# A change to a kernel

A Trainium2 kernel in raw Bass. Each change is traced through the code before it is run; then its result is given, and at the end why.

## The inputs

From the reference program:

~~~python
D_MODEL = 1024
BATCH = 1
SEQ = 256
DEPTH = 1
HEAD_DIM = 64
GRID_W = 64
NA_HEADS = 8
NA_KH = 8
NA_KW = 16
DIL_CONFIGS = ((128, 1), (512, 4), (2048, 16))
DIL_HEADS_PER_GROUP = 4
DIL_HEADS = DIL_HEADS_PER_GROUP * len(DIL_CONFIGS)
DIL_QBLOCK = 64
ROT_DIM = HEAD_DIM // 4
ROPE_THETA = 500000.0
D_FF = -(-8 * D_MODEL // (3 * 256)) * 256
EPS = 1e-6
NEG_INF = -1e30
WA = NA_HEADS * HEAD_DIM
WB = DIL_HEADS * HEAD_DIM
WB_OUT = DIL_HEADS_PER_GROUP * HEAD_DIM
W_IN = 3 * WA + 3 * WB + 2 * D_MODEL
f32 = jnp.float32
DEPTH_2 = 2
D_FF_2 = 2816
CONV_K = 4
SSM_EXPAND = 2
SSM_INNER = SSM_EXPAND * D_MODEL
SSM_HEAD_DIM = 64
SSM_HEADS = SSM_INNER // SSM_HEAD_DIM
SSM_GROUPS = 4
SSM_STATE = 128
SSM_CONV_DIM = SSM_INNER + 2 * SSM_GROUPS * SSM_STATE
SSM_CHUNK = 128
DN_HEADS = 8
DN_HEAD_K = 128
DN_HEAD_V = 128
DN_K_DIM = DN_HEADS * DN_HEAD_K
DN_V_DIM = DN_HEADS * DN_HEAD_V
DN_CONV_DIM = 2 * DN_K_DIM + DN_V_DIM
DN_CHUNK = 64
IN_DIM = sum(IN_SPLIT_SIZES)
def setup_inputs(seed=0):
    out = dict(first_inputs(seed))
    for name, value in second_inputs(seed + 1).items():
        if name != "x":
            out[name + "_2"] = value
    return out
def setup_inputs(seed=0):
    import zlib
    import numpy as np
    out = dict(_drawn_inputs(seed))
    spreads = {}
    factors = {'g_norm1': 8.0,
     'b_gate': 8.0,
     'g_qa': 8.0,
     'g_ka': 8.0,
     'g_qb': 8.0,
     'g_kb': 8.0,
     'rpb': 8.0,
     'ffn1_norm_2': 4.05,
     'ssm_conv_b_2': 3.076,
     'ssm_norm_2': 19.801,
     'dn_norm_2': 30.022,
     'ffn2_norm_2': 5.681,
     'final_norm_2': 8.712,
     'g_norm2': 3.449}
    for name, (base, spread) in spreads.items():
        noise = np.random.default_rng([zlib.crc32(name.encode()), seed]).standard_normal(out[name].shape)
        drawn = base * np.exp(spread * noise) if base else spread * noise
        out[name] = __import__('jax').numpy.asarray(drawn.astype(out[name].dtype))
    for name, factor in factors.items():
        out[name] = (out[name] * factor).astype(out[name].dtype)
    return out
~~~

## The kernel

This version passes the check below. Parts that the changes do not touch are left out, as marked.

~~~python
import concourse.bass as bass
from concourse import mybir
from contextlib import ExitStack
import numpy as np
F32 = mybir.dt.float32
F32R = mybir.dt.float32r
ACT = mybir.ActivationFunctionType
ALU = mybir.AluOpType
AX = mybir.AxisListType
P = 128
S = 256
D = 1024
KT = D // P
HD = 64
# ... lines 15 to 23 left out
NA_HEADS, DIL_SLOTS, DIL_GROUPS = 8, 4, 3
# ... lines 25 to 27 left out
XBC_TILES, QKV_TILES, ZS_TILES, ZD_TILES = 24, 24, 16, 8
CONV_TILES = XBC_TILES + QKV_TILES
# ... lines 30 to 35 left out
PANEL = 2048
RING = 3
PARTS = 2
ROUND = 6
ADA_FIRST, ADA_PANELS = 8, 24
# ... lines 41 to 43 left out
FFN_PANELS = 3 * HID_PAIRS
# ... lines 45 to 47 left out
Q_LAYERS = Q_FFN0 + FFN_PANELS
L_CONV = CONV_TILES // 2
L_ZS, L_ZD, L_GATES = ZS_TILES // 2, ZD_TILES // 2, KT
L_WIDE = L_CONV + L_ZS + L_ZD + L_GATES
L_PROJ, L_WOUT = 12, 4
LQ_FFN1 = 0
LQ_WIDE = LQ_FFN1 + FFN_PANELS
LQ_PROJ = LQ_WIDE + L_WIDE
# ... lines 56 to 64 left out
    at, out = 0, {}
# ... lines 66 to 74 left out
LEVELS = 5
UNITS_DN = 4 * LEVELS
TURNS_DN = 4 + UNITS_DN
# ... lines 78 to 83 left out
PLAIN = range(20, 26)
# ... lines 85 to 89 left out
CONSTS, CONSTS_N = columns([("ident", P), ("cum128", P), ("floor128", P), ("halves", 2), ("ident2", HD), ("pairs", HD),
                            ("levels", LEVELS * HD), ("select", 3 * P)])
ROPES, ROPES_N = columns([("swap", P), ("cos", S), ("sin", S), ("dil", DIL_GROUPS * 2 * S)])
DVE_B1, DVE_LAYER = 256, 512
def build_program(nc, w_stream, ada_stream, x_tok, final_row, pack1, pack2, consts, ropes, na_bias, out_tok):
    with ExitStack() as ctx:
        def sb(name, shape):
            return ctx.enter_context(nc.sbuf_tensor(name, shape, F32))
        def sem(name):
            return ctx.enter_context(nc.semaphore(name))
        ARENA_N = CONV_TILES * S + 10752
        ARENA = sb("ARENA", [P, ARENA_N])
# ... lines 102 to 104 left out
        ring = sb("ring", [P, RING, PANEL])
        H = sb("H", [P, 2, D])
        SQ = sb("SQ", [P, KT * S])
        U = SQ[:, :].rearrange("p (t n) -> p t n", t=KT)
        OUT = SQ[:, :].rearrange("p (t n) -> p t n", t=2)
        def sb_part(name, shape):
            return ctx.enter_context(nc.sbuf_tensor(name, shape, F32R))
        HI, LO = sb_part("HI", [P, PARTS, PANEL]), sb_part("LO", [P, PARTS, PANEL])
        UH, UL = sb_part("UH", [P, KT, S]), sb_part("UL", [P, KT, S])
# ... lines 114 to 117 left out
        CON = sb("CON", [P, CONSTS_N])
# ... lines 119 to 125 left out
        XPAD = sb("XPAD", [P, 2, 2, S + 3])
# ... lines 127 to 139 left out
        BIAS = region(2 * NA_HEADS * S).rearrange("p (m e t n) -> p m e t n", e=2, t=2, n=S)
        ROP = region(ROPES_N)
        SC_AT = taken[0]
        SC = region(2 * 1536).rearrange("p (b n) -> p b n", b=2)
# ... lines 144 to 154 left out
        ADA1 = ARENA[:, 0:ADA_FIRST * PANEL].rearrange("p (b n) -> p b n", b=ADA_FIRST)
# ... lines 156 to 160 left out
        GS = sb("GS", [P, 24])
# ... lines 162 to 205 left out
        bank_pair = [ctx.enter_context(nc.psum_tensor(f"banks{i}", [P, 1024], F32))[:, :].rearrange("p (b n) -> p b n", b=2)
                     for i in range(4)]
        bank = [bank_pair[i // 2][:, i % 2, :] for i in range(8)]
        BLOCKS = [(b, w, j) for j in range(2) for b, w in ((0, 0), (1, 0), (0, 1), (1, 1))]
        def part64(i):
            return slice(HD * i, HD * i + HD)
        def at_block(group, j):
            return slice(P * group + HD * j, P * group + HD * j + HD)
        def inverses(g):
            return TI[:, g, :].rearrange("p (b n) -> p b n", b=2)[:, :, 0:P]
        def inverse_block(b, w, j, g):
            return TI[part64(b ^ w), g, 2 * P * b + HD * j:2 * P * b + HD * j + HD]
        def matrix_block(b, w, j, g):
            return TI[part64(b ^ w), g, 2 * P * b + P + HD * j:2 * P * b + P + HD * j + HD]
        def turned_block(b, w, j, g):
            return TT[part64(b), g, at_block(b ^ w, j)]
# ... lines 222 to 230 stand in the diff
        gu_done, hid_product, hid_turned, hidh_ready = (
# ... lines 232 to 234 left out
        down_done = sem("down_done")
# ... lines 236 to 241 stand in the diff
        out_stored = sem("out_stored")
# ... lines 243 to 245 left out
        rms_ready, nrstd_ready, diag_ready, turned_done, u_ready = (
            sem("rms_ready"), sem("nrstd_ready"), sem("diag_ready"), sem("turned_done"), sem("u_ready"))
        wide_free = sem("wide_free")
# ... lines 249 to 283 left out
        first_ready, turn_done, turn_ready = sem("first_ready"), sem("turn_done"), sem("turn_ready")
        inv_u_done, inv_u_ready, inv_v_done, inv_ready = (
# ... lines 286 to 293 left out
        def con(name):
            return CON[:, CONSTS[name][0]:CONSTS[name][1]]
# ... lines 296 to 301 left out
        def tiles(x, t):
            return x.rearrange("p (t n) -> p t n", t=t)
# ... lines 304 to 309 left out
        FILL_B1_NORM1, FILL_B1_MERGE, FILL_B1_NORM2, FILL_LAYER = 0, 1, 2, 3
        FIRST_BANKS, TURN_BANKS, TURN_BANKS_WOUT = (3, 0, 1, 2), (6, 0, 1, 2), (2, 3, 0, 1)
        DOWNS_B1, DOWNS_LAYER = 2 + 3, 3 + 2 + 3
        block = ctx.enter_context(nc.Block())
        @block.sync
# ... lines 315 to 327 stand in the diff
                    load(r * RING + s, s)
            sp.dma_start(FINAL, final_row).then_inc(final_loaded, 16)
            for j in range(4):
                b, t = j // 2, j % 2
                cols = slice(b * 512, b * 512 + 512)
                sp.wait_ge(out_ready, j + 1)
                sp.dma_start(out_tok[:, t, cols], OUT[:, t, cols]).then_inc(out_stored, 16)
            sp.wait_ge(out_stored, 64)
# ... lines 336 to 349 stand in the diff
                pool.wait_ge(hi_ready, 2 * (q + 1 + panels))
                nc.gpsimd.tensor_tensor(LO[:, q % PARTS, :], ring[:, q % RING, :], HI[:, q % PARTS, :].bitcast(F32),
                                        ALU.subtract).then_inc(lo_ready, 2)
            def split_half(q, h, panels):
                pool.wait_ge(lo_ready, 2 * (q + panels) + h)
                pool.wait_ge(hi_ready, 2 * (q + panels) + h + 1)
                at = slice(h * PANEL // 2, (h + 1) * PANEL // 2)
                nc.gpsimd.tensor_tensor(LO[:, q % PARTS, at], ring[:, q % RING, at], HI[:, q % PARTS, at].bitcast(F32),
                                        ALU.subtract).then_inc(lo_ready, 1)
            split(Q_FFN0 + 1)
            for l in range(LAYERS):
                pool.wait_ge(ul_ready, KT * (FILL_LAYER + 4 * l))
# ... lines 362 to 376 left out
                for g in range(GROUPS):
                    pool.wait_ge(xdt_ready, 8 * l + g + 1)
                    nc.gpsimd.tensor_tensor(tiles(XEND[:, g * 512:(g + 1) * 512], 8),
                                            tiles(XDT[:, 0, g * 512:(g + 1) * 512], 8),
                                            spread(END_A[:, 8 * g:8 * g + 8], HD), ALU.mult).then_inc(xend_ready, 1)
                for i in range(ROW_BUFFERS, 16):
                    pool.wait_ge(seg_ready, 16 * l + i - ROW_BUFFERS + 1)
                    if i - ROW_BUFFERS >= 8:
                        pool.wait_ge(row_exp_ready, 8 * l + i - ROW_BUFFERS - 7)
# ... lines 386 to 396 stand in the diff
                at = slice(h * PANEL // 2, (h + 1) * PANEL // 2)
                return tiles(HI[:, q % PARTS, at], 2), tiles(LO[:, q % PARTS, at], 2)
# ... lines 399 to 403 left out
            def both(parts, f):
                return f(parts[0]), f(parts[1])
            def u_parts(k):
                return UH[:, k, :], UL[:, k, :]
            def turn_rows(n, p, to):
# ... lines 409 to 414 left out
                mm.then_inc(turned_done, 1)
            def scaled_turns(d, banks):
                pe.wait_ge(diag_ready, d + 1)
                for p in range(KT // 2):
# ... lines 419 to 423 left out
                    mm.then_inc(turned_done, 1)
            def rows_product(out, left, right, at, start, stop):
                (lh, ll), (rh, rl) = left, right
# ... lines 427 to 433 stand in the diff
                    both_k = [(k, e) for k in (2 * pair, 2 * pair + 1) for e in range(2)]
                    def part(left, k, e, right, start, stop):
# ... lines 436 to 441 stand in the diff
                        part(low, k, e, UH, start=False, stop=False)
                    pe.wait_ge(ul_ready, KT * fill + 2 * pair + 2)
                    for k, e in both_k:
                        mm = part(high, k, e, UL, start=False, stop=(k == KT - 1))
                return mm
            def wide(w, q, rounds, par, fill=None):
                if fill is not None:
                    src = both(panel(q, rounds), lambda x: tiles(x, KT))
                    pe.wait_ge(wide_free, w + 1)
                    both_tiles((bank[4 + par],), src, fill).then_inc(panel_used, 2)
# ... lines 452 to 459 stand in the diff
                    mm = product(bank[4 + par][:, e * S:(e + 1) * S], both(src, lambda x: x[:, k, e * P:(e + 1) * P]),
                                 u_parts(k), start=(k == 0), stop=(k == KT - 1))
                if e == 1:
                    mm.then_inc(panel_used, 2)
            def plain_half(w, q, rounds, par, e):
                if e == 0:
                    pe.wait_ge(panel_loaded[q % RING], 16 * (q // RING + 1) + 16 * (ROUND // RING) * rounds)
                    pe.wait_ge(wide_free, w + 1)
                src = tiles(ring[:, q % RING, :], KT)
# ... lines 469 to 471 left out
                mm.then_inc(*((panel_used, 2) if e == 0 else (lo_ready, 2)))
# ... lines 473 to 477 left out
                return nc.tensor.matmul(out, column.to_broadcast([P, P]), con("ident"), start=True, stop=True)
            def ffn(f, q0, rounds, fill, turns=None):
# ... lines 480 to 518 left out
                def down(i, q, rr, par, first=False, turning=None):
                    pe.wait_ge(hidden_ready, done + i + 1)
                    for e in range(2):
# ... lines 522 to 529 left out
                        mm.then_inc(panel_used, 1)
                        if e == 0 and turning is not None:
                            turn_hidden(*turning)
                def last_down(i, q, rr, par):
                    pe.wait_ge(hidden_ready, done + i + 1)
                    halves = [half_panel(q, e, rr) for e in range(2)]
                    for b in range(2):
                        for t in range(2):
# ... lines 538 to 541 left out
                            mm.then_inc(*((down_done, 1) if 2 * b + t < 3 else (panel_used, 2)))
# ... lines 543 to 550 left out
                gate_up(10, q0 + 29, rounds, 4)
                down(9, q0 + 31, rounds, 1, turning=(10, 0))
# ... lines 553 to 559 stand in the diff
                    src = tiles(ADA2[:, n % 2, :], KT)
                if n == ADA_FIRST:
                    pe.wait_ge(ada_taken, 1)
                for k in range(KT):
                    group = slice(k % 4 * 32, k % 4 * 32 + 32)
                    mm = nc.tensor.matmul(bank[6][group, 0:S], CPAD[:, k, 31 - n:63 - n], src[:, k, :],
# ... lines 566 to 568 left out
            def ada_columns(batch):
                pe.wait_ge(ada_taken, batch + 1)
                for e in range(2):
                    mm = nc.tensor.matmul(bank[7 - batch][:, 256 + 32 * e:288 + 32 * e], ADA_SUM[:, e * P:(e + 1) * P],
                                          FOLD, start=True, stop=True)
# ... lines 574 to 580 stand in the diff
            ada_columns(0)
            def head_sums(pr):
# ... lines 583 to 590 left out
                    mm = nc.tensor.matmul(bank[0 if first else 7][32 * g:32 * g + 32, 0:S], HALVES[:, 30 - 2 * s:62 - 2 * s],
                                          SQ[:, sq:sq + S], start=(s == 0), stop=(s == (1 if first else 2)))
# ... lines 593 to 598 stand in the diff
                    pe.wait_ge(scored, NA_UNITS)
# ... lines 600 to 616 left out
            def b1_half(q, e):
# ... lines 618 to 620 left out
                src = both(panel(q), lambda x: tiles(x, KT))
# ... lines 622 to 631 left out
            def turn(u):
                if u < NA_UNITS:
                    pe.wait_ge(scaled_ready, u + 1)
                    src, at = SC[:, u % 2, :], (0, S)
                else:
                    d, g = (u - NA_UNITS) // DIL_GROUPS, (u - NA_UNITS) % DIL_GROUPS
                    pe.wait_ge(scaled_ready, NA_UNITS + d + 1)
                    src, at = SC[:, d % 2, :], (g * S, (DIL_GROUPS + g) * S)
# ... lines 640 to 682 left out
            def gate_rows(i, at):
# ... lines 684 to 686 left out
                    pe.wait_ge(gate_rows_ready, 2)
# ... lines 688 to 694 stand in the diff
                head_sums(q - 1)
                ada_rows(ADA_FIRST + q)
# ... lines 697 to 699 left out
            ada_rows(ADA_FIRST + 5)
# ... lines 701 to 758 left out
            for i in range(2):
                src = both(panel(Q_PROJ1 + i), lambda x: tiles(x, 4))
# ... lines 761 to 767 left out
            src = both(panel(Q_PROJ1 + 2), lambda x: tiles(x, 2))
# ... lines 769 to 794 left out
            with pe.Fori(0, LAYERS) as l:
                rounds = l * L_ROUNDS
                fill = FILL_LAYER + 4 * l
                w0 = WIDE0 + L_WIDE * l
# ... lines 799 to 846 left out
                    mm = nc.tensor.transpose(bank[7][:, g * P:(g + 1) * P], CONV[:, B_TILE + g, 0:P], con("ident"))
# ... lines 848 to 898 left out
                        mm = nc.tensor.matmul(bank[banks[g]][:, 0:S], con("ident")[own, 32 * g + c:32 * g + c + 1].to_broadcast([32, P]),
                                              rows[own, :], start=True, stop=True)
# ... lines 901 to 911 left out
                def qk_spread(c):
                    pe.wait_ge(qkr_ready, 2 * l + c // 2 + 1)
                    if c:
                        pe.wait_ge(qk_ready, 4 * l + c)
# ... lines 916 to 924 stand in the diff
                        group_sum((j - 3) // 2)
# ... lines 926 to 969 left out
                def first_turn(g):
# ... lines 971 to 977 left out
                    else:
                        pe.wait_ge(turn_ready, TURNS_DN * l + g - 1)
# ... lines 980 to 984 left out
                    for b, w, j in BLOCKS:
                        e = 2 * w + j
                        mm = nc.tensor.matmul(to[part64(b ^ w), b, P + HD * j:P + HD * j + HD], con("ident")[part64(b), part64(b)],
                                              MT[part64(b), g, e * P + HD * b:e * P + HD * b + HD], start=True, stop=True)
                    for w in range(2):
                        for j in range(2):
                            e = 2 * w + j
# ... lines 992 to 1031 stand in the diff
                                              con("ident")[part64(b ^ w), part64(b ^ w)], start=True, stop=True)
                    mm.then_inc(turn_done, 1)
                def last_u(g):
                    if g == 0:
                        pe.wait_ge(inv_ready, UNITS_DN * (l + 1) - 3)
                        pe.wait_ge(inv_u_ready, UNITS_DN * (l + 1))
                    elif g == 1:
                        pe.wait_ge(inv_ready, UNITS_DN * (l + 1))
# ... lines 1040 to 1047 left out
                def last_v(g):
                    pe.wait_ge(last_u_ready, 4 * l + g + 1)
                    if g < 2:
                        pe.wait_ge(turn_ready, TURNS_DN * (l + 1))
# ... lines 1052 to 1115 left out
                for g in range(4):
# ... lines 1117 to 1128 stand in the diff
                last_u(1)
# ... lines 1130 to 1166 left out
                for c in range(4):
# ... lines 1168 to 1173 left out
                    for half in range(2):
                        src = both(panel(Q_LAYERS + LQ_PROJ + 3 * c + half, rounds), lambda x: tiles(x, KT))
# ... lines 1176 to 1185 left out
                    src = both(panel(Q_LAYERS + LQ_PROJ + 3 * c + 2, rounds), lambda x: tiles(x, KT))
# ... lines 1187 to 1195 left out
        def _(act):
# ... lines 1197 to 1200 left out
            def split_half(q, h, rounds=0):
                act.wait_ge(panel_loaded[q % RING], 16 * (q // RING + 1) + 16 * (ROUND // RING) * rounds)
                if q >= PARTS:
                    act.wait_ge(panel_used, 2 * (q - PARTS + ROUND * rounds) + h + 1)
                at = slice(h * PANEL // 2, (h + 1) * PANEL // 2)
                nc.scalar.activation(HI[:, q % PARTS, at], ring[:, q % RING, at], ACT.Copy).then_inc(hi_ready, 1)
            def split(q, rounds=0):
                split_half(q, 0, rounds)
                split_half(q, 1, rounds)
            def fill_high(counter, before):
                for k in range(KT // 2):
                    act.wait_ge(counter, before(k))
                    nc.scalar.activation(UH[:, 2 * k:2 * k + 2, :], U[:, 2 * k:2 * k + 2, :],
                                         ACT.Copy).then_inc(uh_ready, 2)
# ... lines 1215 to 1295 left out
            load_root()
# ... lines 1297 to 1305 stand in the diff
                                     scale=1.0 / HD).then_inc(hrms_ready, 1)
            def panel_out(q):
                split(q + PARTS)
                kind, i = B1_ORDER[q]
                act.wait_ge(panel_used, 2 * (q + 1))
                if kind == "value":
                    nc.scalar.activation(VT[:, :, i * S:(i + 1) * S], tiles(bank[4 + q % 2][:, :], 2),
                                         ACT.Copy).then_inc(wide_free, 1)
# ... lines 1314 to 1317 left out
                nc.scalar.activation(PROJ[:, at:at + 2, :], tiles(bank[4 + q % 2][:, :], 2), ACT.Copy).then_inc(wide_free, 1)
                if kind == "head":
                    act.wait_ge(wide_free, q + 3)
# ... lines 1321 to 1404 left out
            with act.Fori(0, LAYERS) as l:
                used0 = Q_LAYERS + L_PANELS * l
                rounds = L_ROUNDS * l
                fill = FILL_LAYER + 4 * l
                def ahead(q):
                    split(Q_LAYERS + q + PARTS, rounds)
# ... lines 1411 to 1493 left out
                                         CONV[:, 4 * g:4 * g + 4, :], ACT.Square).then_inc(ysq_ready, 1)
# ... lines 1495 to 1504 stand in the diff
                        act.wait_ge(yg_ready, 8 * l + j - 1)
                    nc.scalar.activation(tiles(ZT[:, j % 2, :], 2), tiles(bank[4 + j % 2][:, :], 2),
                                         ACT.Silu).then_inc(wide_free, 1)
                    if j < SCAN_CONV // 2:
                        for i in range(2):
                            conv_silu(L_CONV - SCAN_CONV + 2 * j + i)
# ... lines 1511 to 1522 left out
                def late_gate(j):
                    q = LQ_WIDE + L_CONV + L_ZS + j
                    ahead(q)
                    act.wait_ge(panel_used, 2 * (used0 + q + 1))
# ... lines 1527 to 1542 left out
                def first_turned(g):
                    act.wait_ge(turn_done, TURNS_DN * l + g + 1)
                    pair = bank_pair[1 if g % 2 == 0 else 3]
# ... lines 1546 to 1655 left out
        def _(dve):
# ... lines 1657 to 1677 left out
            def split_half(q, h, rounds=0):
                dve.wait_ge(hi_ready, 2 * (q + ROUND * rounds) + h + 1)
                at = slice(h * PANEL // 2, (h + 1) * PANEL // 2)
                nc.vector.tensor_tensor(LO[:, q % PARTS, at], ring[:, q % RING, at], HI[:, q % PARTS, at].bitcast(F32),
                                        ALU.subtract).then_inc(lo_ready, 1)
            def split(q, rounds=0):
                dve.wait_ge(hi_ready, 2 * (q + 1 + ROUND * rounds))
                nc.vector.tensor_tensor(LO[:, q % PARTS, :], ring[:, q % RING, :], HI[:, q % PARTS, :].bitcast(F32),
                                        ALU.subtract).then_inc(lo_ready, 2)
# ... lines 1687 to 1700 left out
                    ins = nc.vector.tensor_scalar(DIAG[:, t, :], con("ident"), NRSTD[:, t:t + 1], None, ALU.mult)
# ... lines 1702 to 1718 left out
            def scaled_fill(n, fill, gain, shift=None, banks=TURN_BANKS):
                for p in range(KT // 2):
                    dve.wait_ge(turned_done, 4 * n + p + 1)
                    for e in range(2):
                        k = 2 * p + e
                        nc.vector.tensor_scalar(U[:, k, :], bank[banks[p]][:, e * S:(e + 1) * S], gain[:, k:k + 1],
                                                None if shift is None else shift[:, k:k + 1], ALU.mult,
                                                *(() if shift is None else (ALU.add,))).then_inc(u_ready, 1)
                    if p:
                        fill_low(fill, p - 1)
                fill_low(fill, KT // 2 - 1)
# ... lines 1730 to 1777 left out
            def residual(j, src, scale):
                b, t = j // 2, j % 2
                cols = slice(b * 512, b * 512 + 512)
                if isinstance(scale, float):
                    nc.vector.scalar_tensor_tensor(H[:, t, cols], src, scale, H[:, t, cols],
                                                   ALU.mult, ALU.add).then_inc(residual_ready, 1)
                    return
                need(step(nc.vector.tensor_tensor(RTMP[:, j % 2, :], src, scale[:, cols], ALU.mult)))
                nc.vector.tensor_tensor(H[:, t, cols], H[:, t, cols], RTMP[:, j % 2, :], ALU.add).then_inc(residual_ready, 1)
# ... lines 1787 to 1789 left out
            def ada_take(batch):
                dve.wait_ge(ada_rows_done, (ADA_FIRST, ADA_PANELS)[batch])
                nc.vector.tensor_copy(ADA_SUM[:, :], bank[6][:, 0:S]).then_inc(ada_taken, 1)
            def ada_copy(batch):
                dve.wait_ge(ada_done, batch + 1)
                n = (slice(0, ADA_FIRST), slice(ADA_FIRST, ADA_PANELS))[batch]
                nc.vector.tensor_tensor(mods[:, :, n], tiles(bank[7 - batch][:, 256:320], 2)[:, :, n], b_ada[:, :, n],
                                        ALU.add).then_inc(ada_copied, 1)
# ... lines 1798 to 1818 stand in the diff
                nc.vector.reciprocal(HROOT[:, :], HROOT[:, :]).then_inc(hrstd_ready, 1)
            gains = [GS[:, 16:17]] * 2 + [pk1("g_ka")] * 2 + [GS[:, 17:18]] * 3 + [pk1("g_kb")] * 3
            def head_norm(pr):
                dve.wait_ge(hspread_done, pr // 2 + 1)
                x = PROJ[:, 2 * pr:2 * pr + 2, :]
                nc.vector.scalar_tensor_tensor(x, x, gains[pr], bank_pair[pr % 2][:, :, 0:S],
                                               ALU.mult, ALU.mult).then_inc(hnorm_ready, 1)
            def rotate(pr):
# ... lines 1827 to 1831 left out
                nc.vector.tensor_tensor(x, x, tiles(SQ[:, pr % 4 * 512:pr % 4 * 512 + 512], 2), ALU.add).then_inc(heads_ready, 1)
# ... lines 1833 to 1840 left out
            def na_score(n):
# ... lines 1842 to 1846 left out
                for e in range(2):
                    add = nc.vector.tensor_tensor(SC[:, n % 2, e * S:(e + 1) * S], bank[e][:, 0:S],
# ... lines 1849 to 1852 left out
            def dil_score(d, g):
# ... lines 1854 to 1857 left out
                for e in range(2):
                    at = (e * DIL_GROUPS + g) * S
                    add = nc.vector.tensor_tensor(SC[:, d % 2, at:at + S], bank[e][:, 0:S],
# ... lines 1861 to 1969 left out
            with dve.Fori(0, LAYERS) as l:
# ... lines 1971 to 1974 left out
                fill = FILL_LAYER + 4 * l
                def ahead(q):
                    split(Q_LAYERS + q + PARTS, rounds)
# ... lines 1978 to 2016 left out
                def convolve(j, b):
                    steps = 16 + 192 * l + 8 * j
                    dve.wait_ge(wide_free, WIDE0 + L_WIDE * l + j + 3)
                    for tap in (3, 2, 1, 0):
                        for e2 in range(2):
                            acc, src = conv_out[:, j, e2 * S:(e2 + 1) * S], XPAD[:, b, e2, tap:tap + S]
# ... lines 2023 to 2029 left out
                def convolve_tile(j, b, e2):
# ... lines 2031 to 2033 left out
                    for n, tap in enumerate((2, 1, 0)):
                        src, wt = XPAD[:, b, e2, tap:tap + S], w3[:, j, 4 * e2 + tap:4 * e2 + tap + 1]
# ... lines 2036 to 2072 left out
                def scan_out(m):
# ... lines 2074 to 2076 left out
                    for e2 in range(4):
                        x_ = CONV[:, 4 * g + e2, tok]
                        ins = nc.vector.scalar_tensor_tensor(x_, x_, pk2("ssm_d", 4 * g + e2),
                                                             bank[2 + m % 2][:, e2 * P:(e2 + 1) * P], ALU.mult, ALU.add)
                    ins.then_inc(y_taken, 1)
                for i in range(16):
                    mix(i)
                    if i % 2 == 0 and i >= 2:
                        scan_out(i // 2 - 1)
# ... lines 2086 to 2095 stand in the diff
                    rms = GRMS[:, GROUP_SLOT[g], :]
                    need(step(nc.vector.reciprocal(rms, rms)))
# ... lines 2098 to 2110 left out
                def qk_norm(c):
                    dve.wait_ge(qkb_done, 4 * l + c + 1)
                    for g in range(4):
# ... lines 2114 to 2124 stand in the diff
                    nc.vector.tensor_tensor(x_, x_, tiles(ZT[:, j % 2, :], 2), ALU.mult).then_inc(yg_ready, 1)
                    if j in (3, 5):
# ... lines 2127 to 2129 left out
                ahead(LQ_WIDE + L_CONV + L_ZS - 1)
# ... lines 2131 to 2148 left out
                def first_inverse(g):
# ... lines 2150 to 2159 left out
                    nc.vector.tensor_tensor(x_, each(con("ident2"), 4), x_, ALU.subtract).then_inc(first_ready, 1)
# ... lines 2161 to 2168 left out
                def inverse_masked(n):
                    dve.wait_ge(inv_u_done, UNITS_DN * l + n + 1)
                    if n >= 2:
                        dve.wait_ge(inv_v_done, UNITS_DN * l + n - 1)
                    v = n // 4
                    mask = con("levels")[:, v * HD:(v + 1) * HD]
                    nc.vector.tensor_tensor(UB[:, n % 2, 0:2 * P].rearrange("p (r j n) -> p r j n", r=2, j=2),
                                            bank_pair[0][:, :, 0:P].rearrange("p r (j n) -> p r j n", j=2),
                                            mask.unsqueeze(1).unsqueeze(1).to_broadcast([P, 2, 2, HD]),
                                            ALU.mult).then_inc(inv_u_ready, 1)
                def inverse_update(n):
                    g = n % 4
                    dve.wait_ge(inv_v_done, UNITS_DN * l + n + 1)
                    if n >= 4:
# ... lines 2183 to 2189 stand in the diff
                                            spread(BETA[:, g // 2, 4 * (g % 2):4 * (g % 2) + 4], P), ALU.mult).then_inc(vn_ready, 1)
                def right_side(b):
                    dve.wait_ge(ks_done, 2 * l + b + 1)
                    for e in range(4):
                        at = slice(e * P, (e + 1) * P)
# ... lines 2195 to 2349 left out
    for at in (0, HD):
# ... lines 2351 to 2374 left out
    at = np.where(seen, row_off * (2 * NA_KW - 1) + col_off, flat.shape[1] - 1)
# ... lines 2376 to 2430 left out
~~~

## The check

Each version is built for the chip and then run in the instruction-level simulator with its race detector on. The run must end, and the outputs must be finite and agree with the reference within bounds. A version can fail by a data race, a semaphore race, a deadlock, NaN or inf, wrong values, a read of memory that it has not written, or a refusal by the build. The simulator fills memory that was never written with NaN and refuses most reads of bytes that still belong to an earlier tile. The race detector takes semaphore waits and drains, with what follows from them, as order. Queue order serves between TensorE's matmuls and transposes, except in the row-tile case below; on another engine it does not order a compute instruction's write after an earlier compute instruction's read, whatever the distance. It also counts as data races, when nothing orders them, two engines on one PSUM bank and 32-partition quadrant, reads included; two matmuls from different row tiles of one tiling mode into one bank and quadrant; and two Pool instructions in which different Q7 cores both read or both write the same 16 partitions, the cores being counted from each operand's start partition. A wait on an engine's compute instruction covers its earlier compute instructions. Most reads of SBUF or PSUM bytes last written under another tensor's name are refused, padding included.

## Change 1, to the kernel above

~~~diff
--- before.py
+++ after.py
@@ -222,9 +222,8 @@
         panel_loaded = [sem(f"panel_loaded{i}") for i in range(RING)]
         hi_ready, lo_ready = sem("hi_ready"), sem("lo_ready")
         panel_used = sem("panel_used")
-        early_low = sem("early_low")
         uh_ready, ul_ready = sem("uh_ready"), sem("ul_ready")
-        ada1_loaded = [sem(f"ada1_loaded{i}") for i in range(ADA_FIRST // 2)]
+        ada1_loaded = [sem(f"ada1_loaded{i}") for i in range(ADA_FIRST // 2 + 1)]
         ada2_loaded = [sem(f"ada2_loaded{i}") for i in range(2)]
         ada_rows_done, ada_taken, ada_done, ada_copied = (
             sem("ada_rows_done"), sem("ada_taken"), sem("ada_done"), sem("ada_copied"))
@@ -236,6 +235,7 @@
         oth_ready, otl_ready = sem("oth_ready"), sem("otl_ready")
         branch_hi, branch_lo = sem("branch_hi"), sem("branch_lo")
         x_loaded, pack1_loaded, consts_loaded = sem("x_loaded"), sem("pack1_loaded"), sem("consts_loaded")
+        ident_loaded = sem("ident_loaded")
         bias_loaded = sem("bias_loaded")
         ropes_loaded, pack2_loaded = sem("ropes_loaded"), sem("pack2_loaded")
         fills_done = sem("fills_done")
@@ -315,13 +315,15 @@
         def _(sp):
             sp.dma_start(PK1[:, :], pack1).then_inc(pack1_loaded, 16)
             sp.dma_start(H[:, :, :], x_tok).then_inc(x_loaded, 16)
-            sp.dma_start(CON[:, :], consts).then_inc(consts_loaded, 16)
+            sp.dma_start(con("ident"), consts[:, 0:P]).then_inc(ident_loaded, 16)
             for i in range(ADA_FIRST):
-                sp.dma_start(ADA1[:, i, :], ada_stream[i]).then_inc(ada1_loaded[i // 2], 16)
+                sp.dma_start(ADA1[:, i, :], ada_stream[i]).then_inc(ada1_loaded[min(i // 2, i - 3)], 16)
             def load(q, slot):
                 sp.dma_start(ring[:, slot, :], w_stream[q]).then_inc(panel_loaded[slot], 16)
             for q in range(RING):
                 load(q, q)
+                if q == 1:
+                    sp.dma_start(CON[:, P:CONSTS_N], consts[:, P:CONSTS_N]).then_inc(consts_loaded, 16)
             with sp.Fori(1, N_PANELS // RING) as r:
                 for s in range(RING):
                     sp.wait_ge(lo_ready, 2 * ((r - 1) * RING + s + 1))
@@ -336,14 +338,21 @@
         @block.gpsimd
         def _(pool):
             pool.wait_ge(ada_rows_done, ADA_FIRST)
+            pool.wait_ge(hi_ready, 1)
             for b in range(2):
                 pool.dma_start(ADA2[:, b, :], ada_stream[ADA_FIRST + b]).then_inc(ada2_loaded[b], 16)
-            for b in range(2):
-                pool.dma_start(BIAS[:, 2 * b:2 * b + 2, :, :, :], na_bias[b]).then_inc(bias_loaded, 16)
-            pool.dma_start(ROP, ropes).then_inc(ropes_loaded, 16)
+            for k in range(KT // 2):
+                pool.wait_ge(uh_ready, 2 * k + 2)
+                at = slice(2 * k, 2 * k + 2)
+                nc.gpsimd.tensor_tensor(UL[:, at, :], U[:, at, :], UH[:, at, :].bitcast(F32), ALU.subtract).then_inc(ul_ready, 2)
             for n in range(ADA_FIRST + 2, ADA_PANELS):
                 pool.wait_ge(ada_rows_done, n - 1)
                 pool.dma_start(ADA2[:, n % 2, :], ada_stream[n]).then_inc(ada2_loaded[n % 2], 16)
+                if n in (ADA_FIRST + 2, ADA_FIRST + 3):
+                    b = n - ADA_FIRST - 2
+                    pool.dma_start(BIAS[:, 2 * b:2 * b + 2, :, :, :], na_bias[b]).then_inc(bias_loaded, 16)
+                if n == ADA_FIRST + 5:
+                    pool.dma_start(ROP, ropes).then_inc(ropes_loaded, 16)
             pool.wait_ge(consts_loaded, 16)
             def split(q, panels=0):
                 pool.wait_ge(lo_ready, 2 * (q + panels))
@@ -386,11 +395,8 @@
                     load_rows(i)
         @block.tensor
         def _(pe):
-            def panel(q, rounds=0, early=None):
-                if early is None:
-                    pe.wait_ge(lo_ready, 2 * (q + 1 + ROUND * rounds))
-                else:
-                    pe.wait_ge(early_low, early)
+            def panel(q, rounds=0):
+                pe.wait_ge(lo_ready, 2 * (q + 1 + ROUND * rounds))
                 return HI[:, q % PARTS, :], LO[:, q % PARTS, :]
             def half_panel(q, h, rounds=0):
                 pe.wait_ge(lo_ready, 2 * (q + ROUND * rounds) + h + 1)
@@ -427,7 +433,7 @@
                 nc.tensor.matmul(out, lh[:, at], rh, start=start, stop=False)
                 nc.tensor.matmul(out, lh[:, at], rl, start=False, stop=False)
                 return nc.tensor.matmul(out, ll[:, at], rh, start=False, stop=stop)
-            def both_tiles(outs, src, fill):
+            def both_tiles(outs, src, fill, halves=None):
                 one_bank = len(outs) == 1
                 high, low = src
                 for pair in range(KT // 2):
@@ -436,6 +442,8 @@
                         out = outs[0][:, e * S:(e + 1) * S] if one_bank else outs[e]
                         return nc.tensor.matmul(out, left[:, k, e * P:(e + 1) * P], right[:, k, :], start=start, stop=stop,
                                                 skip_group_check=True)
+                    if halves is not None and pair == 2:
+                        pe.wait_ge(lo_ready, halves + 2)
                     pe.wait_ge(uh_ready, KT * fill + 2 * pair + 2)
                     for k, e in both_k:
                         part(high, k, e, UH, start=(k == 0 and not (one_bank and e)), stop=False)
@@ -452,8 +460,8 @@
                     return
                 for e in range(2):
                     wide_half(w, q, rounds, par, e)
-            def wide_half(w, q, rounds, par, e, early=None):
-                src = both(panel(q, rounds, early), lambda x: tiles(x, KT))
+            def wide_half(w, q, rounds, par, e):
+                src = both(panel(q, rounds), lambda x: tiles(x, KT))
                 if e == 0:
                     pe.wait_ge(wide_free, w + 1)
                 for k in range(KT):
@@ -553,7 +561,7 @@
                 last_down(10, q0 + 32, rounds, 0)
             def ada_rows(n):
                 if n < ADA_FIRST:
-                    pe.wait_ge(ada1_loaded[n // 2], 32)
+                    pe.wait_ge(ada1_loaded[min(n // 2, n - 3)], 32 if n < ADA_FIRST - 2 else 16)
                     src = tiles(ADA1[:, n, :], KT)
                 else:
                     pe.wait_ge(ada2_loaded[n % 2], 16 * ((n - ADA_FIRST) // 2 + 1))
@@ -574,7 +582,7 @@
                 mm.then_inc(ada_done, 1)
             pe.wait_ge(fills_done, 1)
             pe.wait_ge(c_ready, 1)
-            pe.wait_ge(consts_loaded, 16)
+            pe.wait_ge(ident_loaded, 16)
             scaled_turns(0, FIRST_BANKS)
             for n in range(ADA_FIRST):
                 ada_rows(n)
@@ -593,6 +601,7 @@
                 mm.then_inc(hss_ready, 1)
             def head_spread(c):
                 if c == 0:
+                    pe.wait_ge(consts_loaded, 16)
                     pe.wait_ge(hrstd_ready, 1)
                 elif c == 2:
                     pe.wait_ge(hrstd_ready, 2)
@@ -688,7 +697,9 @@
                 for j in range(KT):
                     mm = spread_tokens(bank[6 + j // 4][:, j % 4 * P:(j % 4 + 1) * P], MOD[:, at + j:at + j + 1])
                 mm.then_inc(gate_rows_done, 1)
-            wide(0, 0, 0, 0, FILL_B1_NORM1)
+            pe.wait_ge(lo_ready, 1)
+            pe.wait_ge(wide_free, 1)
+            both_tiles((bank[4],), (tiles(HI[:, 0, :], KT), tiles(LO[:, 0, :], KT)), FILL_B1_NORM1, 0).then_inc(panel_used, 2)
             ada_rows(ADA_FIRST)
             for q in range(1, 5):
                 b1_panel(q)
@@ -916,9 +927,7 @@
                     spread_rows(c, QROOT[:, c // 2, :], Q_BANKS).then_inc(qkb_done, 1)
                 for j in range(L_ZS):
                     if L_CONV + j not in PLAIN:
-                        for e in range(2):
-                            wide_half(w0 + L_CONV + j, Q_LAYERS + LQ_WIDE + L_CONV + j, rounds, j % 2, e,
-                                      l + 1 if L_CONV + j == PLAIN[-1] + 1 else None)
+                        wide(w0 + L_CONV + j, Q_LAYERS + LQ_WIDE + L_CONV + j, rounds, j % 2)
                     if 4 <= j:
                         qk_spread(j - 4)
                     if j % 2 == 1 and j >= 3:
@@ -992,40 +1001,42 @@
                             mm = nc.tensor.matmul(to[part64(w), 0, 2 * P + HD * j:2 * P + HD * j + HD], con("ident")[part64(0), part64(0)],
                                                   MT[part64(0), g, e * P + HD:e * P + P], start=True, stop=True)
                     mm.then_inc(turn_done, 1)
-                def inverse_u(n):
+                def inverse_u(n, r=0):
                     g = n % 4
                     if n < 4:
                         pe.wait_ge(turn_ready, TURNS_DN * l + g + 1)
                     else:
-                        pe.wait_ge(inv_ready, UNITS_DN * l + n - 3)
+                        pe.wait_ge(inv_ready, UNITS_DN * l + 4 * r + n - 3)
                     if n == 0:
                         pe.wait_ge(v_taken, 4 * l + 3)
                         pe.wait_ge(k_taken, 2 * l + 1)
                     else:
-                        pe.wait_ge(inv_u_ready, UNITS_DN * l + n)
+                        pe.wait_ge(inv_u_ready, UNITS_DN * l + 4 * r + n)
                     pe.nop(nofuse=True)
                     for b, w, j in BLOCKS:
                         mm = nc.tensor.matmul(bank_pair[0][part64(b), b ^ w, HD * j:HD * j + HD], matrix_block(b, w, j, g),
                                               inverse_block(b, w, j, g), start=True, stop=True)
                     mm.then_inc(inv_u_done, 1)
-                def inverse_v(n):
+                def inverse_v(n, r=0):
                     g = n % 4
-                    pe.wait_ge(inv_u_ready, UNITS_DN * l + n + 1)
-                    if n >= 4:
-                        pe.wait_ge(turn_ready, TURNS_DN * l + n + 1)
+                    pe.wait_ge(inv_u_ready, UNITS_DN * l + 4 * r + n + 1)
+                    if n >= 2:
+                        pe.wait_ge(turn_ready, TURNS_DN * l + 4 * r + n + 1)
                     if n == 0:
+                        pe.wait_ge(wide_free, 2 + w0 + L_CONV + L_ZS + 4)
+                    elif n == 1:
                         pe.wait_ge(turn_ready, TURNS_DN * l + 3)
                     else:
-                        pe.wait_ge(inv_ready, UNITS_DN * l + n)
+                        pe.wait_ge(inv_ready, UNITS_DN * l + 4 * r + n - 1)
                     pe.nop(nofuse=True)
                     for b, w, j in BLOCKS:
-                        mm = nc.tensor.matmul(bank_pair[1][part64(b ^ w), b, HD * j:HD * j + HD], turned_block(b, w, j, g),
+                        mm = nc.tensor.matmul(bank_pair[2 - n % 2][part64(b ^ w), b, HD * j:HD * j + HD], turned_block(b, w, j, g),
                                               UB[part64(b), n % 2, at_block(b ^ w, j)], start=True, stop=True)
                     mm.then_inc(inv_v_done, 1)
-                def inverse_turn(n):
+                def inverse_turn(n, r=0):
                     g = n % 4
-                    pe.wait_ge(inv_ready, UNITS_DN * l + n + 1)
-                    pe.wait_ge(turn_ready, TURNS_DN * l + n + 4)
+                    pe.wait_ge(inv_ready, UNITS_DN * l + 4 * r + n + 1)
+                    pe.wait_ge(turn_ready, TURNS_DN * l + 4 * r + n + 4)
                     pe.nop(nofuse=True)
                     for b, w, j in BLOCKS:
                         mm = nc.tensor.matmul(bank_pair[3][part64(b), b ^ w, HD * j:HD * j + HD], inverse_block(b, w, j, g),
@@ -1117,12 +1128,20 @@
                     first_turn(g)
                 inverse_u(0)
                 inverse_u(1)
-                for n in range(UNITS_DN):
+                inverse_v(0)
+                inverse_u(2)
+                inverse_v(1)
+                inverse_u(3)
+                inverse_turn(0)
+                with pe.Fori(0, LEVELS - 1) as r:
+                    for n in range(2, 6):
+                        inverse_v(n, r)
+                        inverse_u(n + 2, r)
+                        inverse_turn(n - 1, r)
+                for n in range(UNITS_DN - 2, UNITS_DN):
                     inverse_v(n)
-                    if n + 2 < UNITS_DN:
-                        inverse_u(n + 2)
-                    if n:
-                        inverse_turn(n - 1)
+                    inverse_turn(n - 1)
+                pe.wait_ge(inv_ready, UNITS_DN * (l + 1) - 1)
                 late_wide(L_ZD, 0)
                 inverse_turn(UNITS_DN - 1)
                 last_u(0)
@@ -1297,9 +1316,17 @@
             for j in range(4):
                 square(0, j)
             root(0)
-            split(0)
-            split(1)
-            fill_high(u_ready, lambda k: 2 * k + 2)
+            def first_high(k):
+                act.wait_ge(u_ready, 2 * k + 2)
+                nc.scalar.activation(UH[:, 2 * k:2 * k + 2, :], U[:, 2 * k:2 * k + 2, :], ACT.Copy).then_inc(uh_ready, 2)
+            split_half(0, 0)
+            first_high(0)
+            split_half(0, 1)
+            first_high(1)
+            first_high(2)
+            split_half(1, 0)
+            first_high(3)
+            split_half(1, 1)
             def head_root(i):
                 act.wait_ge(hss_ready, (NA_PAIRS, HEAD_PAIRS)[i])
                 nc.scalar.activation(HROOT[:, :], bank[7 * i][:, 0:S], ACT.Sqrt, bias=EPST[:, :],
@@ -1495,10 +1522,9 @@
                 def qk_root(i):
                     act.wait_ge(qkss_done, 2 * l + i + 1)
                     nc.scalar.activation(QROOT[:, i, :], bank[6 + i][:, 0:S], ACT.Sqrt, bias=EPST[:, :]).then_inc(qkrms_ready, 1)
-                ahead(LQ_WIDE + L_CONV)
                 act.wait_ge(y_taken, 8 * l + 8)
                 for j in range(L_ZS):
-                    if 1 <= j < L_ZS - 1:
+                    if j < L_ZS - 1:
                         ahead(LQ_WIDE + L_CONV + j)
                     act.wait_ge(lo_ready if L_CONV + j in PLAIN else panel_used, 2 * (used0 + LQ_WIDE + L_CONV + j + 1))
                     if j >= 2:
@@ -1798,21 +1824,29 @@
                 dve.wait_ge(ada_copied, batch + 1)
             sum_squares(0)
             reciprocal_rms(0)
-            dve.wait_ge(consts_loaded, 16)
+            dve.wait_ge(ident_loaded, 16)
             diagonals(0)
             ident4 = tiles(con("ident"), 4)
             need(step(nc.vector.tensor_tensor(FOLD, ident4[:, 0, :], ident4[:, 1, :], ALU.add)))
             need(step(nc.vector.tensor_tensor(FOLD, FOLD, ident4[:, 2, :], ALU.add)))
             need(step(nc.vector.tensor_tensor(FOLD, FOLD, ident4[:, 3, :], ALU.add)))
             ada_take(0)
-            split(0)
             shift1, scale1, gate1, shift2, scale2, gate2 = [MOD[:, 8 * i:8 * i + 8] for i in range(6)]
             ada_copy(0)
             step(nc.vector.scalar_tensor_tensor(GS[:, 0:8], scale1, 1.0, pk1("g1", 0, 8), ALU.add, ALU.mult))
             step(nc.vector.tensor_scalar(GS[:, 16:17], pk1("g_qa"), HD ** -0.5, None, ALU.mult))
             need(step(nc.vector.tensor_scalar(GS[:, 17:18], pk1("g_qb"), HD ** -0.5, None, ALU.mult)))
-            scaled_fill(0, FILL_B1_NORM1, GS[:, 0:8], shift1, FIRST_BANKS)
-            split(1)
+            for p in range(KT // 2):
+                dve.wait_ge(turned_done, p + 1)
+                for k in (2 * p, 2 * p + 1):
+                    at = k % 2 * S
+                    nc.vector.tensor_scalar(U[:, k, :], bank[FIRST_BANKS[p]][:, at:at + S], GS[:, k:k + 1], shift1[:, k:k + 1],
+                                            ALU.mult, ALU.add).then_inc(u_ready, 1)
+                if p in (0, 2):
+                    split_half(0, p // 2)
+            split_half(1, 0)
+            split_half(1, 1)
+            dve.wait_ge(consts_loaded, 16)
             nc.vector.tensor_copy(HALVES[:, 30:32], con("halves")).then_inc(halves_ready, 1)
             def head_reciprocal(i):
                 dve.wait_ge(hrms_ready, i + 1)
@@ -2086,10 +2120,6 @@
                     for p, at in enumerate((-2,) + SCAN_SLOTS):
                         if 4 <= i - at <= 5:
                             convolve_tile(L_CONV - SCAN_CONV + p, p % 2, i - at - 4)
-                q26 = Q_LAYERS + LQ_WIDE + PLAIN[-1] + 1
-                dve.wait_ge(hi_ready, 2 * (q26 + 1 + ROUND * rounds))
-                nc.vector.tensor_tensor(LO[:, q26 % PARTS, :], ring[:, q26 % RING, :], HI[:, q26 % PARTS, :].bitcast(F32),
-                                        ALU.subtract).then_inc(early_low, 1)
                 scan_out(7)
                 def group_norm(g):
                     dve.wait_ge(yrms_ready, 4 * l + g + 1)
@@ -2114,11 +2144,9 @@
                         x_ = QKV[:, 4 * c + g, :]
                         ins = nc.vector.tensor_tensor(x_, x_, bank[Q_BANKS[g]][:, 0:S], ALU.mult)
                     ins.then_inc(qk_ready, 1)
-                dve.wait_ge(early_low, l + 1)
-                dve.wait_ge(lo_ready, 2 * (q26 + ROUND * rounds))
-                dve.sem_inc(lo_ready, 2)
+                dve.wait_ge(lo_ready, 2 * (Q_LAYERS + LQ_WIDE + PLAIN[-1] + 1 + ROUND * rounds))
                 for j in range(L_ZS):
-                    if 1 <= j < L_ZS - 1:
+                    if j < L_ZS - 1:
                         ahead(LQ_WIDE + L_CONV + j)
                     dve.wait_ge(wide_free, 2 + WIDE0 + L_WIDE * l + L_CONV + j + 1)
                     x_ = CONV[:, 2 * j:2 * j + 2, :]
@@ -2183,7 +2211,7 @@
                         dve.wait_ge(inv_ready, UNITS_DN * l + n - 3)
                     if n >= UNITS_DN - 4:
                         nc.vector.memset(tiles(TT[part64(1), g, :], 4)[:, :, part64(0)], 0.0)
-                    nc.vector.tensor_tensor(inverses(g), inverses(g), bank_pair[1][:, :, 0:P], ALU.subtract).then_inc(inv_ready, 1)
+                    nc.vector.tensor_tensor(inverses(g), inverses(g), bank_pair[2 - n % 2][:, :, 0:P], ALU.subtract).then_inc(inv_ready, 1)
                 def new_values(g):
                     dve.wait_ge(vn_done, 4 * l + g + 1)
                     nc.vector.tensor_tensor(tiles(VN[:, g, :], 4), tiles(bank[g][:, :], 4),
~~~

### Trace

1. The hunks, in order.
 - Semaphores: `early_low` goes, `ada1_loaded` grows from 4 to 5 entries, `ident_loaded` is new.
 - SP: CON is loaded in two parts (ident, then columns P onward after ring load 1). The ADA1 loads increment `ada1_loaded[min(i // 2, i - 3)]`.
 - Pool: it waits for hi_ready 1, computes UL for fill 0 in four pairs, and issues the BIAS and ROP loads inside the ADA2 loop.
 - PE: `panel` and `wide_half` lose `early`; `both_tiles` gains `halves`; `ada_rows` waits with new indices and values; `ident_loaded` is awaited early and `consts_loaded` in `head_spread(0)`; wide 0 is written out.
 - PE, layer: plain `wide` calls; the inverse units are rolled in `Fori(0, 4)`, and V alternates between bank_pair[2] and bank_pair[1].
 - ACT: first splits and UH fills are interleaved; the `ahead` at j = 0 moves into the loop.
 - DVE: ident wait, first fill with half splits, removed early LO, the update reads bank_pair[2 - n % 2].

2. ADA1 loads: which semaphore does each of the eight increment? `ADA_FIRST` is 8, and the list has 8 // 2 + 1 = 5 entries, indices 0 to 4. The index is `min(i // 2, i - 3)`:
 - i=0: min(0, -3) = -3, Python entry 2.
 - i=1: min(0, -2) = -2, entry 3.
 - i=2: min(1, -1) = -1, entry 4.
 - i=3: min(1, 0) = 0.
 - i=4: min(2, 1) = 1.
 - i=5: min(2, 2) = 2.
 - i=6: min(3, 3) = 3.
 - i=7: min(3, 4) = 3.
 Totals: entry 0 gets 16, entry 1 gets 16, entry 2 gets 32, entry 3 gets 48, entry 4 gets 16. Negative indices are legal in a Python list, so the program is still constructed.

3. The PE side: `pe.wait_ge(ada1_loaded[min(n // 2, n - 3)], 32 if n < ADA_FIRST - 2 else 16)`.
 - n=0: entry 2 at least 32. Both increments, loads 0 and 5, are needed. The wait is exact and covers slot 0.
 - n=1: entry 3 at least 32. Loads 1, 6 and 7 each add 16, 48 in total. Any two of them, or a mixture of their engine increments, meet it.
 - n=2: entry 4 at least 32. Only load 2 adds, so its final value is 16.
 - n=3: entry 0 at least 32, final value 16.
 - n=6 and n=7: entry 3 at least 16, with three possible suppliers.

4. Could queue order rescue n=1? All eight loads are issued by SP with no wait between them. The Trainium skill's page on DMA bandwidth and descriptors states that completion is not FIFO per issuing engine, and that two DMAs in flight on one semaphore let a wait pass before the earlier one has landed. So 32 on entry 3 does not identify load 1. Does the preceding n=0 wait order it? That wait covers loads 0 and 5, which says nothing of 6 or 7. The PE waits ahead of it, `fills_done`, `c_ready`, `ident_loaded` and `diag_ready`, name no ADA1 load either. The third 16 is also unordered with the wait. This is a semaphore race.

5. Is there any further increment for entry 4? The printed users of `ada1_loaded` are the SP loop and `ada_rows`. PE would therefore stop at n=2 for ever, if it gets there. `ada_rows_done` would not reach 8, so Pool's `pool.wait_ge(ada_rows_done, ADA_FIRST)` and DVE's `ada_take(0)` would stay blocked. That is a certain hang, but it stands one PE wait behind the race of step 4, and SP's ADA1 loads all land regardless of PE's stop.

6. CON in two parts: ident is columns 0 to P by `columns`, and the rest is `CON[:, P:CONSTS_N]`. DVE `diagonals(0)` and FOLD read ident only, after `ident_loaded`. HALVES is copied after `dve.wait_ge(consts_loaded, 16)`, and PE head sums are downstream of that copy. The split has writers for both parts under the same name.

7. First fill: ACT issues halves h0, UH pair 0, h1, pairs 1 and 2, and so on, with hi_ready 1 to 4. DVE `split_half(0, 0)` waits for hi_ready 1 and `split_half(0, 1)` for 2. PE starts with lo_ready 1 and, at pair 2, waits for `halves + 2` = 2. Pairs 0 and 1 read k = 0 to 3, which is the first 1024 columns of HI and LO, exactly half 0. Pool then writes UL pair k after uh_ready 2k + 2, which implies u_ready for those tiles. Increments are 2 each, total 8 = KT. Operands are SBUF, so Pool is legal. Pool works on all 128 partitions, each Q7 core on its own 16.

8. Could the Pool reordering hang? Pool waits for hi_ready 1 and uh_ready before ADA2 loads 10 onward. ACT's first splits precede these and wait only on panel loads and u_ready, and DVE's u_ready rests on the first ADA batch. PE needs ADA2 loads 8 and 9 first, already issued. No cycle beyond step 5.

9. Removed early LO: the old code produced q26's LO early and posted lo_ready later. The new j = 0 `ahead(LQ_WIDE + L_CONV)` in both ACT and DVE splits q = LQ_WIDE + 24 + 2, the same panel 26. DVE first waits for lo_ready 2 × (that panel's index), i.e. the plain panels counted through 25. Counts agree.

10. Rolled inverse units: trip r, n = 2 to 5 stands for unit 4r + n, covering 2 to 17. The parity of n, the group n % 4, and the buffer n % 2 are unchanged by 4r. U runs 4 to 19 and turn 1 to 16; the tail does V 18, 19 and turns 17, 18, then 19. The `n < 4` branch is only reached by U for unrolled units. V of unit 2 waits for `turn_ready` + 3, an already reached first-turn count. Bank reuse: V(n) writes bank_pair[2 - n % 2] after inv_ready n - 1, which covers update n - 2 reading the same pair. V(0) on pair 2 waits for `wide_free` to see banks 4 and 5 emptied; the final `inv_ready` wait before `late_wide` protects bank 4 from update 18. The deciding late_gate lines are left out in part, and nothing printed contradicts it.

11. Weighing. Two faults come from one expression, `min(i // 2, i - 3)`. The wait for n=1 wants 32 out of 48 offered by three DMAs, of which loads 6 and 7 are unordered with it, and PE meets it first. The wait for n=2 wants 32 from a semaphore that ends at 16. The later hang is certain, though a detector that judges only a finished run might report it in place of the race. The forecast is a semaphore race at `ada1_loaded[3]`, with deadlock as the close alternative.

Verdict before the run: it fails with a semaphore race (chance of passing: 2 in 100).

### Result

The version failed with a semaphore race.

~~~text
SemaphoreRace: PE (I-323) waits for semaphore $111 ada1_loaded3 >= 32, which can be met by SP (I-69) (incremented it to 32) and also by SP (I-70) (incremented it to 48): on hardware the wait may pass after either.
~~~

## Trying a fix

Steps 2 to 4 found it: at n=1 PE (I-323) wants 32 on `ada1_loaded3`, while SP's loads 1, 6 and 7 offer 48; I-69 and I-70 are two of them. A repair must pair loads as the waited values assume, so `max` replaces `min` at both places.

~~~diff
--- before.py
+++ after.py
@@ -318,5 +318,5 @@
             sp.dma_start(con("ident"), consts[:, 0:P]).then_inc(ident_loaded, 16)
             for i in range(ADA_FIRST):
-                sp.dma_start(ADA1[:, i, :], ada_stream[i]).then_inc(ada1_loaded[min(i // 2, i - 3)], 16)
+                sp.dma_start(ADA1[:, i, :], ada_stream[i]).then_inc(ada1_loaded[max(i // 2, i - 3)], 16)
             def load(q, slot):
                 sp.dma_start(ring[:, slot, :], w_stream[q]).then_inc(panel_loaded[slot], 16)
@@ -562,5 +562,5 @@
             def ada_rows(n):
                 if n < ADA_FIRST:
-                    pe.wait_ge(ada1_loaded[min(n // 2, n - 3)], 32 if n < ADA_FIRST - 2 else 16)
+                    pe.wait_ge(ada1_loaded[max(n // 2, n - 3)], 32 if n < ADA_FIRST - 2 else 16)
                     src = tiles(ADA1[:, n, :], KT)
                 else:
~~~

With `max`, loads 0 to 5 pair on entries 0, 1 and 2, each ending at 32, and loads 6 and 7 have entries 3 and 4 alone, each ending at 16. Every PE wait equals its semaphore's total, so the race and the hang of step 5 both go. No count elsewhere moves. What remains is a fault hidden behind the first, most likely in the rolled inverse units or their bank pair 2, whose `wide_free` order rests partly on left-out lines. Chance of passing: 88 in 100.

The patched version passed the check.

The pass bears out the pairing of loads with waits; the patched version was not run on a chip. The patch cures the fault: it changes only which semaphore each load increments and which one PE waits on. It gives up no overlap and no part of the change. Both uses of the formula are mended, and no further place shows the slip. The forecast's doubt about the inverse units brought no failure, though no run tested that hunk alone.

## Why change 1 failed

A wait that several unordered DMAs can meet identifies none of them unless it asks for all that they add. The message applies this rule, and the Trainium skill's DMA page supports it, since completion is not FIFO per issuing engine. Before the change each pair of ADA1 loads had `ada1_loaded[i // 2]` to itself, and PE waited for the pair's full sum.

A chip would be harmed too: at n = 2 the wait for 32 on entry 4, which ends at 16, never passes (not run).

The trace in hindsight. The forecast was right, and steps 2 to 4 decided it. Step 10 is false in "V(n) writes bank_pair[2 - n % 2] after inv_ready n - 1, which covers update n - 2 reading the same pair" as applied to n = 1: V(1) waits for `turn_ready` + 3 instead, and only from n = 2 is it `inv_ready`. The hang of step 5 follows from the code but was not run; the patched version lacks it, its entry 1 receiving loads 2 and 3, 32 in all. The pass also settles for the simulator the doubt of step 10, which rested partly on left-out lines of `late_gate`.

To carry over. When DMA loads are regrouped over a list of semaphores by an index formula, evaluate it for every load, negative Python indices included, and check for each wait that its value can be reached and that every increment it does not count is ordered after the wait or after the increments it counts.
